# A change to a kernel

A Trainium2 kernel in Tile. Each change is traced through the code before it is run; then its result is given, and at the end why.

## The inputs

From the reference program:

~~~python
D_MODEL = 1024
BATCH = 1
SEQ = 256
DEPTH = 2
DEC_BATCH = 8
DEC_SEQ = 4
PAST_LEN = 2048
PAGE_SIZE = 128
CONV_CH = D_MODEL // 2
CONV_K = 31
RET_HEADS = 4
RET_DK = (D_MODEL // 2) // RET_HEADS
RET_DV = RET_DK
RET_QK = RET_HEADS * RET_DK
RET_WIDTH = RET_HEADS * RET_DV
MIX_WIDTH = CONV_CH + RET_WIDTH
MIX_IN = 2 * CONV_CH + 2 * RET_QK + 2 * RET_WIDTH
RET_CHUNK = 128
ROPE_BASE = 10000.0
D_FF = 4 * D_MODEL
N_MEM = 256
CA_HEADS = 4
CA_HEAD_DIM = D_MODEL // CA_HEADS
EPS = 1e-6
GN_EPS = 1e-5
kernel_name = "hymba_conformer_retnet_decoder_step"
F32 = jnp.float32
_drawn_inputs = setup_inputs
def setup_inputs(seed: int = 0) -> dict:
    key = jax.random.key(seed)
    ks = iter(jax.random.split(key, 40))
    def nrm(shape, scale):
        return jax.random.normal(next(ks), shape, F32) * scale
    def gain(shape):
        return 1.0 + 0.05 * jax.random.normal(next(ks), shape, F32)
    return {
        "x_prompt": nrm((BATCH, SEQ, D_MODEL), 1.0),
        "x_sample": nrm((DEC_BATCH, DEC_SEQ, D_MODEL), 1.0),
        "state_conv": nrm((DEPTH, DEC_BATCH, CONV_K - 1, CONV_CH), 0.5),
        "state_ret": nrm((DEPTH, DEC_BATCH, RET_HEADS, RET_DK, RET_DV), 0.3),
        "cache_mem_k": nrm((DEPTH, DEC_BATCH, N_MEM, CA_HEADS, CA_HEAD_DIM), 1.0),
        "cache_mem_v": nrm((DEPTH, DEC_BATCH, N_MEM, CA_HEADS, CA_HEAD_DIM), 1.0),
        "mem_prompt": nrm((BATCH, N_MEM, D_MODEL), 1.0),
        "g_ffn1": gain((DEPTH, D_MODEL)),
        "w1_ffn1": nrm((DEPTH, D_MODEL, D_FF), D_MODEL ** -0.5),
        "w3_ffn1": nrm((DEPTH, D_MODEL, D_FF), D_MODEL ** -0.5),
        "w2_ffn1": nrm((DEPTH, D_FF, D_MODEL), D_FF ** -0.5),
        "g_mix": gain((DEPTH, D_MODEL)),
        "w_in": nrm((DEPTH, D_MODEL, MIX_IN), D_MODEL ** -0.5),
        "conv_w": nrm((DEPTH, CONV_K, CONV_CH), CONV_K ** -0.5),
        "conv_b": nrm((DEPTH, CONV_CH), 0.02),
        "conv_ln_g": gain((DEPTH, CONV_CH)),
        "conv_ln_b": nrm((DEPTH, CONV_CH), 0.02),
        "ret_gn_g": gain((DEPTH, RET_HEADS, RET_DV)),
        "w_out": nrm((DEPTH, MIX_WIDTH, D_MODEL), MIX_WIDTH ** -0.5),
        "g_ca": gain((DEPTH, D_MODEL)),
        "g_mem": gain((DEPTH, D_MODEL)),
        "w_cq": nrm((DEPTH, D_MODEL, D_MODEL), D_MODEL ** -0.5),
        "w_ck": nrm((DEPTH, D_MODEL, D_MODEL), D_MODEL ** -0.5),
        "w_cv": nrm((DEPTH, D_MODEL, D_MODEL), D_MODEL ** -0.5),
        "w_co": nrm((DEPTH, D_MODEL, D_MODEL), D_MODEL ** -0.5),
        "g_ffn2": gain((DEPTH, D_MODEL)),
        "w1_ffn2": nrm((DEPTH, D_MODEL, D_FF), D_MODEL ** -0.5),
        "w3_ffn2": nrm((DEPTH, D_MODEL, D_FF), D_MODEL ** -0.5),
        "w2_ffn2": nrm((DEPTH, D_FF, D_MODEL), D_FF ** -0.5),
        "g_final": gain((D_MODEL,)),
    }
def setup_inputs(seed=0):
    import zlib
    import numpy as np
    out = dict(_drawn_inputs(seed))
    spreads = {}
    factors = {'conv_ln_b': 5.187, 'g_ca': 8.0}
    for name, (base, spread) in spreads.items():
        noise = np.random.default_rng([zlib.crc32(name.encode()), seed]).standard_normal(out[name].shape)
        drawn = base * np.exp(spread * noise) if base else spread * noise
        out[name] = __import__('jax').numpy.asarray(drawn.astype(out[name].dtype))
    for name, factor in factors.items():
        out[name] = (out[name] * factor).astype(out[name].dtype)
    return out
~~~

## The kernel

This version passes the check below. Parts that the changes do not touch are left out, as marked.

~~~python
from contextlib import ExitStack
import numpy as np
import concourse.bass as bass
import concourse.tile as tile
from concourse import mybir
from concourse._compat import with_exitstack
F32 = mybir.dt.float32
F32R = mybir.dt.float32r
AF = mybir.ActivationFunctionType
ALU = mybir.AluOpType
AX = mybir.AxisListType
PSUM = bass.MemoryType.PSUM
PASSES = [(e, u, w) for e in range(2) for u, w in ((0, 0), (1, 0), (0, 1))]
L = 2
NP = 256
NS = 32
NT = NP + NS
NB = 8
PAST = 2048
EPS = 1e-6
GN_EPS = 1e-5
CONV_K = 31
CA_SCALE = 256.0 ** -0.5
V_FFN1, V_MIX, V_CA, V_MEM, V_FFN2 = 0, 8, 16, 24, 32
V_CW, V_CB, V_LG, V_LB, V_GN = 40, 164, 168, 172, 176
NV = 180
WARM = 10
def _log_gamma():
    return np.log1p(-np.exp2(-5.0 - np.arange(4, dtype=np.float32))).astype(np.float32)
def _constants():
# ... lines 31 to 33 left out
    pos = np.concatenate(
        [np.arange(NP, dtype=np.float32), np.tile(PAST + np.arange(4, dtype=np.float32), NB)]
# ... lines 36 to 59 left out
    bmask = np.tile(b[:, None] == np.arange(NB)[None], (4, 1))
# ... lines 61 to 64 left out
    at, o = {}, 0
    for k, v in parts.items():
        at[k] = (o, v.shape[1])
# ... lines 68 to 70 left out
def trunk_kernel(ctx: ExitStack, tc: tile.TileContext, d, o, cat):
    nc = tc.nc
    V, S, P, G = nc.vector, nc.scalar, nc.tensor, nc.gpsimd
    gamma4 = [float(np.float32(np.exp(4.0 * float(g)))) for g in _log_gamma()]
    def pool(name, bufs, **kw):
        return ctx.enter_context(tc.tile_pool(name=name, bufs=bufs, **kw))
    const = pool("const", 1)
    xp = pool("xp", 1)
    rawp = pool("rawp", 5)
# ... lines 80 to 88 left out
    def page(shape, dt=F32):
        t = pgp.tile(shape, dt, tag="pg", name="pg")
        return t
    def tmp(shape=(128, NT), dt=F32):
        t = tmpp.tile(list(shape), dt, tag="tmp", name="tmp")
        return t
    def small(n):
        t = smallp.tile([128, n], F32, tag="small", name="small")
        return t
    def mm_bank():
        t = psm.tile([128, 512], F32, tag="mm", name="mm")
        return t
    def sm_bank():
        t = pss.tile([128, 512], F32, tag="sm", name="sm")
        return t
    def conv_bank():
        t = psc.tile([128, 512], F32, tag="cv", name="cv")
        return t
    def later(n):
        return tc.high_priority(offset=-n)
    def sooner(n):
        return tc.high_priority(offset=n)
    def tt(out, a, b, op):
        return V.tensor_tensor(out=out, in0=a, in1=b, op=op)
    def act(out, in_, func=AF.Copy, **kw):
        return S.activation(out=out, in_=in_, func=func, **kw)
    ncst = sum(w for _, w in cat.values())
    cst = const.tile([128, ncst], F32, name="cst")
    vec = const.tile([128, L * NV + 8], F32, name="vec")
    ones = const.tile([128, 128], F32, name="ones")
    epst = const.tile([128, 1], F32, name="epst")
    def C(name, a=0, n=None, rows=slice(0, 128)):
        off, w = cat[name]
        return cst[rows, off + a:off + (w if n is None else a + n)]
    def vcol(l, base, k):
        i = l * NV + base + k
        return vec[:, i:i + 1]
    def ident(n=128):
        return C("ident", 0, n, slice(0, n))
    tiles = []
    first = {}
    TAP_LATER = 500
    for l in range(L):
        for name, src, kind in (
            [("w13a", d["w13"][2 * l], "split"), ("w2a", d["w2"][2 * l], "split"),
             ("win", d["win"][l], "pool"), ("wck", d["wsq"][l, 1], "pool"),
             ("wcv", d["wsq"][l, 2], "split"), ("wout", d["wsq"][l, 0], "split"),
             ("wcq", d["wsq"][l, 3], "split"), ("wco", d["wsq"][l, 4, 0:1], "split"),
             ("vv", d["vv"][l], "raw"), ("wco1", d["wsq"][l, 4, 1:4], "split"),
             ("w13b", d["w13"][2 * l + 1], "split"), ("w2b", d["w2"][2 * l + 1], "split")]
        ):
            first[l, name] = len(tiles)
            for i in range(src.shape[0]):
                tiles.append((src[i], kind))
    NTL = len(tiles)
    raw, his, los = {}, {}, {}
    splits = [i for i, t in enumerate(tiles) if t[1] != "raw"]
    state = dict(load=0, hi=0, lo=0)
    raw_done = set()
    split_done = set()
    def pump(max_split=NTL):
        moved = True
        while moved:
            moved = False
            j = state["load"]
            if j < NTL and (j < 5 or (j - 5) in raw_done):
                t = rawp.tile([128, 2048], F32, tag="raw", name="raw")
                for sl in HEAD if j == 0 else pieces(1):
                    nc.sync.dma_start(out=t[:, sl], in_=tiles[j][0][:, sl])
                    if j == 0 and sl.start:
                        load_x(nc.sync)
                raw[j] = t
                if j == 2:
                    nc.sync.dma_start(out=vec, in_=d["vec"])
                if j == 6:
                    memt.extend(mem_load(p, nc.sync) for p in range(2))
                if j == 8:
                    nc.sync.dma_start(out=cst, in_=d["cst_tab"])
                state["load"] += 1
                moved = True
            n = state["hi"]
            if n < min(len(splits), max_split) and splits[n] in raw and (n < 3 or splits[n - 3] in split_done):
                t = hip.tile([128, 2048], F32R, tag="hi", name="hi")
                for sl in HEAD if n == 0 else pieces(4 if n == 1 else 2):
                    hi_ins[n] = act(t[:, sl], raw[splits[n]][:, sl])
                his[splits[n]] = t
                state["hi"] += 1
                moved = True
            n = state["lo"]
            if n < state["hi"] and (n < 2 or splits[n - 2] in split_done):
                i = splits[n]
                t = lop.tile([128, 2048], F32R, tag="lo", name="lo")
                on_pool = tiles[i][1] == "pool"
                for sl in HEAD if n == 0 else pieces(4 if on_pool or n == 1 else 2):
                    lo_ins[n] = (G if on_pool else V).tensor_tensor(
                        out=t[:, sl], in0=raw[i][:, sl], in1=his[i].bitcast(F32)[:, sl],
                        op=ALU.subtract)
                los[i] = t
                raw_done.add(i)
                raw.pop(i)
                state["lo"] += 1
                moved = True
    HEAD = [slice(0, 256), slice(256, 768), slice(768, 1280), slice(1280, 2048)]
    hi_ins, lo_ins = {}, {}
    def pieces(n):
        w = 2048 // n
        return [slice(w * q, w * q + w) for q in range(n)]
    def retire(i):
        if tiles[i][1] != "raw":
            split_done.add(i)
            his.pop(i)
            los.pop(i)
        else:
            raw_done.add(i)
            raw.pop(i)
        pump()
    def mm_pass(ps, w, i, col, k, x, start, stop):
        sl = slice(k * 256 + col * 128, k * 256 + col * 128 + 128)
        P.matmul(ps, lhsT=w[i][:, sl], rhs=x[k // 4][:, k % 4, :], start=start, stop=stop)
    def mm3(ps, i, col, k, xh, xl, start, stop):
        mm_pass(ps, his, i, col, k, xh, start, False)
        mm_pass(ps, los, i, col, k, xh, False, False)
        mm_pass(ps, his, i, col, k, xl, False, stop)
    proj_banks = []
    def proj(i, xh, xl, late=0, outer=False, spare=False, mid=None):
        pa, pb = (sm_bank(), sm_bank()) if spare else (mm_bank(), mm_bank())
        proj_banks[:] = [pa, pb]
        ps = (pa[:, :NT], pb[:, :NT])
        n = 8 - late
        order = ([(c, q) for q in range(n) for c in range(2)] if outer
                 else [(c, q) for c in range(2) for q in range(n)])
        for col, q in order:
            if mid and (col, q) == (0, 6):
                mid()
            mm3(ps[col], i, col, q, xh, xl, q == 0, q == 7)
        for q in range(n, 8):
            for col in range(2):
                mm_pass(ps[col], his, i, col, q, xh, False, False)
                mm_pass(ps[col], los, i, col, q, xh, False, False)
        for col in range(2):
            for q in range(n, 8):
                mm_pass(ps[col], his, i, col, q, xl, False, q == 7)
        return ps
    def rsqrt_from(ps, scale, n=NT, out=None):
        y, t = tmp(), tmp()
        act(y[:, :n], ps, AF.Abs_reciprocal_sqrt, scale=scale)
        tt(t[:, :n], y[:, :n], y[:, :n], ALU.mult)
        V.scalar_tensor_tensor(out=t[:, :n], in0=ps, scalar=-0.5 * scale, in1=t[:, :n],
                               op0=ALU.mult, op1=ALU.mult)
        V.scalar_tensor_tensor(out=out, in0=t[:, :n], scalar=1.5, in1=y[:, :n],
                               op0=ALU.add, op1=ALU.mult)
    def norm_scale(xh, xl, k, g):
        hi, lo = xh[k // 4][:, k % 4, :], xl[k // 4][:, k % 4, :]
        act(hi, X[:, k, :], AF.Copy, scale=g)
        V.scalar_tensor_tensor(out=lo, in0=X[:, k, :], scalar=g, in1=hi.bitcast(F32),
                               op0=ALU.mult, op1=ALU.subtract)
    def norm_chunk(xh, xl, acc, k, g):
        norm_scale(xh, xl, k, g)
        square_chunk(acc, X[:, k, :], k)
    def square_chunk(acc, src, k, n=NT):
        if isinstance(acc, list) and k == 7:
            t = tmp()
            act(t[:, :n], src, AF.Square)
            acc.append(t)
            return
        if isinstance(acc, list):
            acc = acc[0]
        if k == 0:
            act(acc[:, :n], src, AF.Square)
            return
        t = tmp()
        act(t[:, :n], src, AF.Square)
        return add_square(acc[:, :n], t[:, :n], k, 1024)
    def add_square(acc, t, k, width):
        if k == 1:
            V.scalar_tensor_tensor(out=acc, in0=acc, scalar=EPS * width / 128, in1=t,
                                   op0=ALU.add, op1=ALU.add)
        else:
            return tt(acc, acc, t, ALU.add)
    def new_rs():
        t = rsp.tile([128, NT], F32, tag="rs", name="rs", bufs=2)
        return t
    def rms_finish(acc, n=NT, out=None):
        b = sm_bank()
        P.matmul(b[:, :n], lhsT=ones, rhs=acc[:, :n], start=True, stop=True)
        rs = out if out is not None else new_rs()
        rsqrt_from(b[:, :n], 1.0 / 1024, n, rs[:, :n])
        return rs
    def new_xg():
        return [page([128, 4, NT], F32R) for _ in range(2)], [page([128, 4, NT], F32R) for _ in range(2)]
    def new_acc():
        t = rsp.tile([128, NT], F32, tag="acc", name="acc", bufs=2)
        return t
    def mem_load(p, q):
        t = page([128, 4, NP])
        q.dma_start(out=t, in_=d["memT"][:, 4 * p:4 * p + 4, :])
        return t
    memt = []
    def mem_squares():
        macc = new_acc()
        for kk in range(8):
            square_chunk(macc, memt[kk // 4][:, kk % 4, :], kk, NP)
        memt[:] = [macc]
    def ffn(l, which, xh, xl, acc, nxt):
        i0 = first[l, "w13" + which]
        gh, gl = [], []
        rs = None
        lead = l == 0 and which == "a"
        def gated(f, ps):
            t1, t3 = tmp(), tmp()
            tt(t1, ps[0], rs, ALU.mult)
            act(t1, t1, AF.Silu)
            out = tt(t3, ps[1], rs, ALU.mult)
            if lead and f == 2:
                with tc.issue_after(held[1].ins):
                    retire(i0 + f)
            elif not lead or f > 2:
                retire(i0 + f)
            if f % 4 == 0:
                gh.append(page([128, 4, NT], F32R))
                gl.append(page([128, 4, NT], F32R))
            tt(t3, t3, t1, ALU.mult)
            hi, lo = gh[-1][:, f % 4, :], gl[-1][:, f % 4, :]
            act(hi, t3)
            tt(lo, t3, hi.bitcast(F32), ALU.subtract)
            return out
        held, got = [], []
        for f in range(32):
            i = i0 + f
            early = lead and f == 2
            ps = proj(i, xh, xl, late=2 if f == 0 else 0, outer=f == 0 or lead and f == 1, spare=early,
                      mid=(lambda: got.append(rms_finish(acc))) if early else None)
            if lead and f < 2:
                held.append(ps)
                if f == 0:
                    retire(i)
                    with tc.issue_after(hi_ins[2].ins), tc.issue_after(lo_ins[2].ins), sooner(400):
                        for k in range(8):
                            tail = square_chunk(acc, X[:, k, :], k)
                        act(small(1), epst, AF.Abs_reciprocal_sqrt)
                else:
                    with tc.issue_after(tail.ins):
                        retire(i)
                continue
            if f == 0:
                rs = rms_finish(acc)
            if early:
                rs = got[0]
                for e in range(2):
                    held[e] = gated(e, held[e])
            if lead:
                if f == 8:
                    mem_squares()
                if f == 10:
                    macc = memt.pop()
                    rms_finish(macc, NP, mrs)
                    b = sm_bank()
                    for mc in range(2):
                        P.matmul(b[:, mc:mc + 1], lhsT=macc[:, 128 * mc:128 * mc + 128],
                                 rhs=ones[:, 0:1], start=True, stop=True)
                    rsqrt_from(b[:, 0:2], 1.0 / 1024, 2, mrt)
            gated(f, ps)
        i0 = first[l, "w2" + which]
        nh, nl = (None, None) if nxt is None else new_xg()
        nacc = new_acc() if nxt is not None else [new_acc()]
        for c in range(4):
            pa, pb = mm_bank(), mm_bank()
            ps = (pa[:, :NT], pb[:, :NT])
            for r in range(4):
                i = i0 + 4 * c + r
                for col in range(2):
                    for k in range(8):
                        mm3(ps[col], i, col, k, gh[2 * r:2 * r + 2], gl[2 * r:2 * r + 2],
                            r == 0 and k == 0, r == 3 and k == 7)
                if r < 3:
                    retire(i)
            for col in range(2):
                k = 2 * c + col
                V.scalar_tensor_tensor(out=X[:, k, :], in0=ps[col], scalar=0.5, in1=X[:, k, :],
                                       op0=ALU.mult, op1=ALU.add)
                if nxt is None:
                    square_chunk(nacc, X[:, k, :], k)
                    act(X[:, k, :], X[:, k, :], AF.Copy, scale=vec[:, L * NV + k:L * NV + k + 1])
                else:
                    norm_chunk(nh, nl, nacc, k, nxt(k))
            retire(i)
            if nxt is None and c == 2:
                act(small(1), X[:, 5, 0:1], AF.Abs_reciprocal_sqrt)
        return nh, nl, nacc
    def mixing(l, xh, xl, acc):
# ... lines 379 to 386 left out
        O = page([128, 8, 128])
        st = {}
        def glu(c, ps):
            t, g = ps[0], tmp()
            tt(g, ps[1], st["rs"], ALU.mult)
            act(g, g, AF.Sigmoid)
            tt(t, t, st["rs"], ALU.mult)
            tt(uP[:, c, 30:286], t[:, :NP], g[:, :NP], ALU.mult)
            tt(uS[:, c, :, 30:34], t[:, NP:].rearrange("p (b l) -> p b l", b=NB),
               g[:, NP:].rearrange("p (b l) -> p b l", b=NB), ALU.mult)
        def conv_sample(c, bank):
            w = bank[:, NT:NT + 32]
            act(w[:, 0:CONV_K], vec[:, l * NV + V_CW + 31 * c:l * NV + V_CW + 31 * c + CONV_K])
            pr = page([128, NB, 4, CONV_K])
            u = uS[:, c, :, 0:4]
            win = bass.AP(u.tensor, u.offset, [u.ap[0], (34, NB), (1, 4), (1, CONV_K)])
            wb = bass.AP(w.tensor, w.offset, [w.ap[0], (0, NB), (0, 4), (1, CONV_K)])
            tt(pr, wb, win, ALU.mult)
            ys = y[:, c, NP:NT]
            V.tensor_reduce(out=ys.rearrange("p (b l) -> p b l", b=NB), in_=pr, axis=AX.X, op=ALU.add)
# ... lines 407 to 430 left out
        def rot(ps, dst):
            b = sm_bank()[:, :NT]
            act(b[0:64, :], ps[64:128, :])
            act(b[64:128, :], ps[0:64, :])
            tt(dst, ps, st["cr"], ALU.mult)
            tt(b, b, st["sr"], ALU.mult)
            tt(dst, b, dst, ALU.add)
        def qk(h, ps):
            q, k = tmp(), tmp()
            rot(ps[0], q)
            rot(ps[1], k)
            act(ksam[:, h, :], k[:, NP:])
            act(qsam[:, h, :], q[:, NP:])
            G.tensor_tensor(out=qdz[:, h, :].rearrange("p (b s) -> p b s", s=36)[:, :, 0:4],
                            in0=q[:, NP:].rearrange("p (b l) -> p b l", l=4),
                            in1=C("qds", 32 * h, 32).rearrange("p (b l) -> p b l", l=4), op=ALU.mult)
            kq[h] = (q, k)
        def vg(h, ps):
            v, g = tmp(), tmp()
            tt(v, ps[0], st["rs"], ALU.mult)
            tt(g, ps[1], st["rs"], ALU.mult)
            act(sg[:, h, :], g, AF.Silu)
            act(vsam[:, h, :], v[:, NP:])
            vh[h] = v
        def rA(h):
            q, k = kq.pop(h)
            tp, sc = sm_bank(), sm_bank()
# ... lines 458 to 467 left out
            rp[h] = pg
        def rB(h):
            v = vh.pop(h)
            tp = sm_bank()
            for c in range(2):
                sl = slice(128 * c, 128 * c + 128)
                P.transpose(tp[:, sl], v[:, sl], ident())
            act(rp[h][:, 256:512], tp[:, 0:256])
        def rC(h):
            pg = rp.pop(h)
            ob = sm_bank()
# ... lines 479 to 490 left out
        bs = rsp.tile([128, 9, 6], F32, tag="bs", name="bs")
        mv9 = rsp.tile([128, 9, 2], F32, tag="mv9", name="mv9")
        def rS0():
            stk = st["stk"] = page([128, 2, 4, 96], F32R)
            ks = tmp([128, 4, NS])
            G.tensor_tensor(out=ks, in0=ksam, in1=C("kds").rearrange("p (h t) -> p h t", h=4), op=ALU.mult)
            for n, src in enumerate((ks, vsam)):
                hi = stk[:, n, :, 0:32]
                act(hi, src)
                act(stk[:, n, :, 64:96] if n else stk[:, n, :, 32:64], src)
                G.tensor_tensor(out=stk[:, n, :, 32:64] if n else stk[:, n, :, 64:96], in0=src,
                                in1=hi.bitcast(F32), op=ALU.subtract)
# ... lines 503 to 525 left out
        def rS2():
# ... lines 527 to 536 left out
            OS = tmp([128, 128])
# ... lines 538 to 540 left out
        def rS3(e):
            for h in range(4):
                b = sm_bank()
                for n in range(2):
                    P.matmul(b[:, 256 * n:256 * n + 256], lhsT=st["kt"][:, 128 * h:128 * h + 128],
                             rhs=st["ve"][2 * e + n][0:96, :, h, :], start=True, stop=True)
                t = s0[h][:, 4 * e:4 * e + 4, :].rearrange("p b v -> p (b v)")
                V.scalar_tensor_tensor(out=t, in0=t, scalar=gamma4[h], in1=b,
                                       op0=ALU.mult, op1=ALU.add)
                if e == 1:
                    G.dma_start(out=o["rets"][l, h], in_=s0[h])
        def gn():
# ... lines 553 to 565 left out
            for n in range(9):
                t = O[:, n, :] if n < 8 else st["OS"]
                act(t, t, AF.Identity, scale=r[:, n:n + 1], bias=nm[:, n:n + 1])
        mh, ml = [None] * 2, [None] * 2
        def gate():
            mh[1], ml[1] = page([128, 4, NT], F32R), page([128, 4, NT], F32R)
            sb = sm_bank()
            P.transpose(sb[:, 0:128], st["OS"], ident())
            for e in range(2):
                b = sm_bank()
                for n in range(4):
                    P.transpose(b[:, 128 * n:128 * n + 128], O[:, 4 * e + n, :], ident())
                for h in (2 * e, 2 * e + 1):
                    t = sg[:, h, :]
                    V.scalar_tensor_tensor(out=t[:, :NP], in0=b[:, 256 * (h % 2):256 * (h % 2) + 256],
                                           scalar=vcol(l, V_GN, h), in1=t[:, :NP],
                                           op0=ALU.mult, op1=ALU.mult)
                    V.scalar_tensor_tensor(out=t[:, NP:], in0=sb[:, 32 * h:32 * h + 32],
                                           scalar=vcol(l, V_GN, h), in1=t[:, NP:],
                                           op0=ALU.mult, op1=ALU.mult)
                    act(mh[1][:, h, :], t)
                    tt(ml[1][:, h, :], t, mh[1][:, h, :].bitcast(F32), ALU.subtract)
        def c1():
            b = sm_bank()
            for c in range(4):
                act(y[:, c, NP:], y[:, c, NP:], AF.Identity, bias=vcol(l, V_CB, c))
            ya, yb = tmp(), tmp()
            tt(ya, y[:, 0, :], y[:, 1, :], ALU.add)
            tt(yb, y[:, 2, :], y[:, 3, :], ALU.add)
            tt(ya, ya, yb, ALU.add)
            P.matmul(b[:, :NT], lhsT=ones, rhs=ya, start=True, stop=True)
            mu = tmp()
            act(mu, b[:, :NT], AF.Copy, scale=1.0 / 512)
            for c in range(4):
                tt(y[:, c, :], y[:, c, :], mu, ALU.subtract)
                t = tmp()
                act(t, y[:, c, :], AF.Square)
                if c:
                    add_square(sq, t, c, 512)
                else:
                    sq = t
            st["sq"] = sq
        def c2():
            b = sm_bank()
            P.matmul(b[:, :NT], lhsT=ones, rhs=st["sq"], start=True, stop=True)
            r = tmp()
            rsqrt_from(b[:, :NT], 1.0 / 512, NT, r)
            mh[0], ml[0] = page([128, 4, NT], F32R), page([128, 4, NT], F32R)
            for c in range(4):
                t = y[:, c, :]
                tt(t, t, r, ALU.mult)
                act(t, t, AF.Silu, scale=vcol(l, V_LG, c), bias=vcol(l, V_LB, c))
                V.tensor_copy(out=mh[0][:, c, :], in_=t)
                tt(ml[0][:, c, :], t, mh[0][:, c, :].bitcast(F32), ALU.subtract)
        mn = [None] * 4
        def mem(p):
            st["mem", p] = mem_load(p, nc.scalar)
        def memn(p):
            t = st.pop(("mem", p))
            for kk in range(4 * p, 4 * p + 4):
                if kk % 2 == 0:
                    mn[kk // 2] = page([128, 2, 2, NP], F32R)
                g, src = vcol(l, V_MEM, kk), t[:, kk - 4 * p, :]
                hi, lo = mn[kk // 2][:, kk % 2, 0, :], mn[kk // 2][:, kk % 2, 1, :]
                act(hi, src, AF.Copy, scale=g)
                V.scalar_tensor_tensor(out=lo, in0=src, scalar=g, in1=hi.bitcast(F32),
                                       op0=ALU.mult, op1=ALU.subtract)
        mk, mv, cvb = [None] * 2, [None] * 2, [None] * 2
        def ck_tile(n):
            i = first[l, "wck"] + n
            if n % 2 == 0:
                mk[n // 2] = page([128, 4, NP])
            for col in range(2):
                b = mm_bank()
                for kk in range(8):
                    sl = slice(kk * 256 + col * 128, kk * 256 + col * 128 + 128)
                    m = mn[kk // 2][:, kk % 2]
                    P.matmul(b[:, :NP], lhsT=his[i][:, sl], rhs=m[:, 0, :], start=kk == 0, stop=False)
                    P.matmul(b[:, :NP], lhsT=his[i][:, sl], rhs=m[:, 1, :], start=False, stop=False)
                    P.matmul(b[:, :NP], lhsT=los[i][:, sl], rhs=m[:, 0, :], start=False, stop=kk == 7)
                c = 2 * n + col
                tt(mk[c // 4][:, c % 4, :], b[:, :NP], mrs, ALU.mult)
            retire(i)
            if n % 2:
                G.dma_start(out=o["memk"][l, n // 2], in_=mk[n // 2])
        def cv_tile(n):
            i, cb = first[l, "wcv"] + n, n // 2
            for mc in range(2):
# ... lines 654 to 658 left out
                for e in range(4):
                    kk, sl = 4 * (n % 2) + e, slice(e * 512, e * 512 + 512)
                    mh_, ml_ = (mn[kk // 2][:, kk % 2, u, 128 * mc:128 * mc + 128] for u in range(2))
                    P.matmul(b, lhsT=mh_, rhs=his[i][:, sl], start=kk == 0, stop=False)
                    P.matmul(b, lhsT=ml_, rhs=his[i][:, sl], start=False, stop=False)
                    P.matmul(b, lhsT=mh_, rhs=los[i][:, sl], start=False, stop=kk == 7)
                if n % 2:
                    act(mv[mc][:, 512 * cb:512 * cb + 512], b, AF.Copy, scale=mrt[:, mc:mc + 1])
# ... lines 667 to 669 left out
                    G.dma_start(out=o["memv"][l, 128 * mc:128 * mc + 128, :], in_=mv[mc])
        def load_s0():
            for h in range(4):
                t = page([128, NB, 128])
                G.dma_start(out=t, in_=d["s0"][l, h])
                s0.append(t)
        def u_out():
            G.dma_start(out=o["convp"][l], in_=uP[:, :, 256:286])
            for c in range(4):
                G.dma_start(out=o["convs"][l, :, c], in_=uS[:, c, :, 4:34])
        def at(f, *a):
            return lambda: f(*a)
        steps = {
            4: [u_out], 5: [at(mem, 0), at(mem, 1)], 6: [at(rA, 0)], 7: [at(rB, 0)],
            8: [at(rC, 0), at(rA, 1)], 9: [at(rB, 1), at(memn, 0)], 10: [at(rC, 1), at(rA, 2), at(memn, 1)],
            11: [rS0, at(rB, 2), load_s0], 12: [at(rC, 2), at(rA, 3)], 13: [at(rB, 3), rS1],
            14: [at(rC, 3), rS2], 15: [gn], 16: [at(rS3, 0), c1], 17: [gate], 18: [at(rS3, 1), c2],
        }
        for n in range(20):
            if n < 12:
                i = i0 + n
                ps = proj(i, xh, xl, late=2 if n == 0 else 0)
                if n == 0:
                    st["rs"] = rs = rms_finish(acc)
                    st["cr"], st["sr"] = misc[:, 0:NT], misc[:, NT:2 * NT]
                    tt(st["cr"], C("cos"), rs, ALU.mult)
                    tt(st["sr"], C("sin"), rs, ALU.mult)
                if n < 4:
                    glu(n, ps)
                    bank = proj_banks[0]
                    with later(TAP_LATER):
                        conv_sample(n, bank)
                        if n % 2:
                            for f in conv_prompt(n - 1):
                                f()
                elif n % 2 == 0:
                    qk((n - 4) // 2, ps)
                else:
                    vg((n - 4) // 2, ps)
                retire(i)
            elif n < 16:
                ck_tile(n - 12)
            else:
                cv_tile(n - 16)
            for s in steps.get(n, ()):
# ... lines 715 to 719 left out
        for n in range(0, 4, 2):
            pair = []
            for e in range(2):
                pa, pb = mm_bank(), mm_bank()
                pair.append((pa[:, :NT], pb[:, :NT]))
            for ks in (range(4, 8), range(4)):
                for e in range(2):
# ... lines 727 to 738 left out
    def load_k(l, h):
        kt[h] = [page([128, 4, NP]) for _ in range(4)]
        for e in range(4):
            G.dma_start(out=kt[h][e], in_=d["kT"][l, h, e])
    def cross(l, xh, xl, acc, mk, mv, nxt):
        i0 = first[l, "wcq"]
        qs, ms, vs, ps_ = {}, {}, {}, {}
        qz = [page([128, 4, NT]) for _ in range(2)]
        for p in range(2):
            G.memset(qz[p], 0.0)
        pp = [None] * 2
        sc = sm_bank()
        def softmax(s3, p3, n):
            mx, sm = small(n), small(n)
            V.reduce_max(out=mx, in_=s3, axis=AX.X)
            V.tensor_scalar(out=mx, in0=mx, scalar1=-CA_SCALE, scalar2=None, op0=ALU.mult)
            for e in range(n):
                act(p3[:, e, :], s3[:, e, :], AF.Exp, scale=CA_SCALE, bias=mx[:, e:e + 1],
                    accum_out=sm[:, e:e + 1])
            rc = small(n)
            V.reciprocal(out=rc, in_=sm)
            for e in range(n):
                V.tensor_scalar(out=p3[:, e, :], in0=p3[:, e, :], scalar1=rc[:, e:e + 1],
                                scalar2=None, op0=ALU.mult)
        def split_into(src, part, whole):
            hi, lo = whole[:, part, :], whole[:, slice(part.start + 2, part.stop + 2), :]
            act(hi, src)
            tt(lo, src, hi.bitcast(F32), ALU.subtract)
        def split_mk(h):
            ms[h] = page([128, 4, NP], F32R)
            split_into(mk[h // 2][:, 2 * (h % 2):2 * (h % 2) + 2, :], slice(0, 2), ms[h])
        def split_mv(h):
            vs[h] = page([128, 4, NP], F32R)
            for mc in range(2):
                split_into(mv[mc][:, None, 256 * h:256 * h + 256], slice(mc, mc + 1), vs[h])
        def s_sample(h):
            for g in range(2):
                for dc in range(2):
                    c = 2 * h + dc
                    for r in range(4):
                        a = 36 * (4 * g + r) - 4 * g
                        P.matmul(sc[32 * r:32 * r + 32, :NP], lhsT=qz[c // 4][:, c % 4, a:a + 32],
                                 rhs=kt[h][2 * dc + g][:, r, :], start=h == 0 and g == 0 and dc == 0,
                                 stop=h == 3 and g == 1 and dc == 1, tile_position=(0, 32 * r))
            kt.pop(h)
        def s_prompt(h):
            b = sm_bank()
            for lt in range(2):
                for n, (dc, u, w) in enumerate(PASSES):
                    P.matmul(b[:, 256 * lt:256 * lt + 256],
                             lhsT=qs[h][:, 2 * u + dc, 128 * lt:128 * lt + 128],
                             rhs=ms[h][:, 2 * w + dc, :], start=n == 0, stop=n == 5)
            if h % 2 == 0:
                pp[h // 2] = page([128, 4, NP])
            softmax(b.rearrange("p (t m) -> p t m", t=2), pp[h // 2][:, 2 * (h % 2):2 * (h % 2) + 2, :], 2)
        rs = None
        for n in range(4):
            i = i0 + n
            ps = proj(i, xh, xl, late=2 if n == 0 else 0)
            if n == 0:
                rs = rms_finish(acc)
            for col in range(2):
                c = 2 * n + col
                if col == 0:
                    qs[n] = page([128, 4, NP], F32R)
                q = tmp()
                tt(q[:, :NP], ps[col][:, :NP], rs[:, :NP], ALU.mult)
                split_into(q[:, None, :NP], slice(col, col + 1), qs[n])
                tt(qz[c // 4][:, c % 4, :].rearrange("p (b s) -> p b s", s=36)[:, :, 8 * n:8 * n + 4],
                   ps[col][:, NP:].rearrange("p (b l) -> p b l", l=4),
                   rs[:, NP:].rearrange("p (b l) -> p b l", l=4), ALU.mult)
            retire(i)
            split_mk(n)
            if n:
                s_prompt(n - 1)
                s_sample(n - 1)
            if 1 <= n:
                load_k(l, n + 1) if n < 3 else None
        psam = page([128, 1, NP])
        for h in range(2):
            split_mv(h)
        s_sample(3)
        with sooner(300):
            softmax(sc[:, :NP].rearrange("p (t m) -> p t m", t=1), psam, 1)
        s_prompt(3)
        pz = [page([128, 4, NT]) for _ in range(2)]
        for mc in range(2):
            G.memset(pz[mc], 0.0)
        ah, al = new_xg()
        def tr(h):
            b = mm_bank()
            for lt in range(2):
                for mc in range(2):
                    P.transpose(b[:, 256 * mc + 128 * lt:256 * mc + 128 * lt + 128],
                                pp[h // 2][:, 2 * (h % 2) + lt, 128 * mc:128 * mc + 128], ident())
            ps_[h] = page([128, 4, NP], F32R)
            split_into(b.rearrange("p (a b) -> p a b", a=2), slice(0, 2), ps_[h])
            if h > 1:
                split_mv(h)
        def pv(h):
            for dc in range(2):
                c = 2 * h + dc
                ob = mm_bank()
                for n, (mc, u, w) in enumerate(PASSES):
                    P.matmul(ob[:, :NP], lhsT=vs[h][:, 2 * u + mc, 128 * dc:128 * dc + 128],
                             rhs=ps_[h][:, 2 * w + mc, :], start=n == 0, stop=n == 5)
                hi = ah[c // 4][:, c % 4, :NP]
                act(hi, ob[:, :NP])
                tt(al[c // 4][:, c % 4, :NP], ob[:, :NP], hi.bitcast(F32), ALU.subtract)
        def tr_sample():
            tb = sm_bank()
            for mc in range(2):
                P.transpose(tb[:, 128 * mc:128 * mc + 128], psam[:, 0, 128 * mc:128 * mc + 128], ident())
            for mc in range(2):
                for g in range(2):
                    V.tensor_copy(
                        out=pz[mc].rearrange("p h (b s) -> p h b s", s=36)[:, :, 4 * g:4 * g + 4, 0:4],
                        in_=tb[:, 128 * mc:128 * mc + 128].rearrange(
                            "p (r h g l) -> p g h r l", r=4, h=4, g=2)[:, g])
        so = sm_bank()
        i0 = first[l, "vv"]
        def pv_sample(b):
            for mc in range(2):
                for h in range(4):
                    P.matmul(so[32 * h:32 * h + 32, :256], lhsT=pz[mc][:, h, 32 * b:32 * b + 32],
                             rhs=raw[i0 + b][:, 1024 * mc + 256 * h:1024 * mc + 256 * h + 256],
                             start=b == 0 and mc == 0, stop=b == NB - 1 and mc == 1,
                             tile_position=(0, 32 * h))
            retire(i0 + b)
        def o_sample():
            sx = tmp([128, 256])
            act(sx, so[:, :256])
            tb = sm_bank()
            for dc in range(2):
                P.transpose(tb[:, 128 * dc:128 * dc + 128], sx[:, 128 * dc:128 * dc + 128], ident())
            for p in range(2):
                src = tb[:, 0:256].rearrange("p (d h t) -> p h d t", d=2, h=4)[:, 2 * p:2 * p + 2]
                hi = ah[p].rearrange("p (h d) t -> p h d t", d=2)[:, :, :, NP:]
                lo = al[p].rearrange("p (h d) t -> p h d t", d=2)[:, :, :, NP:]
                act(hi, src)
                tt(lo, src, hi.bitcast(F32), ALU.subtract)
        tr(0)
        tr(1)
        with sooner(300):
            tr_sample()
        tr(2)
# ... lines 885 to 889 left out
        pv(1)
        for b in range(5, 8):
            pv_sample(b)
        with later(40):
            pv(2)
        o_sample()
        with later(40):
            pv(3)
        nh, nl = new_xg()
        nacc = new_acc()
        for n in range(4):
            i = first[l, "wco1"] + n - 1 if n else first[l, "wco"]
            ps = proj(i, ah, al, late=2 if n == 0 else 0)
            for col in range(2):
                kk = 2 * n + col
                tt(X[:, kk, :], ps[col], X[:, kk, :], ALU.add)
                norm_chunk(nh, nl, nacc, kk, nxt(kk))
            retire(i)
        return nh, nl, nacc
    xg = xp.tile([128, 8 + 8 * NT], F32, name="X")
    X = xg[:, 8:].rearrange("p (k t) -> p k t", k=8)
    mrs = rsp.tile([128, NP], F32, tag="mrs", name="mrs")
    mrt = rsp.tile([128, 2], F32, tag="mrt", name="mrt")
    xq = [(0, 8 + NT), (8 + NT, 8 + 3 * NT), (8 + 3 * NT, 8 + 5 * NT), (8 + 5 * NT, 8 + 8 * NT)]
    def load_x(q):
        a, b = xq.pop(0)
        q.dma_start(out=xg[:, a:b], in_=d["xT"][:, a:b])
    load_x(nc.scalar)
    G.memset(ones, 1.0)
    G.memset(epst, GN_EPS)
    act(small(1), epst, AF.Silu)
    warm = sm_bank()
    for n in range(WARM):
        P.matmul(warm[:, 0:128], lhsT=ones, rhs=ones, start=True, stop=True)
    xh, xl = new_xg()
    acc = new_acc()
    pump(1)
    for k in range(8):
        norm_scale(xh, xl, k, xg[:, k:k + 1])
    pump()
    for l in range(L):
        xh, xl, acc = ffn(l, "a", xh, xl, acc, lambda k: vcol(l, V_MIX, k))
        xh, xl, acc, mk, mv = mixing(l, xh, xl, acc)
        xh, xl, acc = cross(l, xh, xl, acc, mk, mv, lambda k: vcol(l, V_FFN2, k))
        last = l == L - 1
        xh, xl, acc = ffn(l, "b", xh, xl, acc,
                          None if last else lambda k: vcol(l + 1, V_FFN1, k))
    b, rs = sm_bank(), new_rs()
    for n, t in enumerate(acc):
        P.matmul(b[:, :NT], lhsT=ones, rhs=t, start=n == 0, stop=n == len(acc) - 1)
    rsqrt_from(b[:, :NT], 1.0 / 1024, NT, rs)
    for n, (a, e) in enumerate(((0, 1), (1, 4), (4, 7), (7, 8))):
        tt(X[:, a:e, :], X[:, a:e, :], bass.AP(rs.tensor, rs.offset, [rs.ap[0], (0, e - a), (1, NT)]),
           ALU.mult)
        (S if n % 2 else nc.sync).dma_start(out=o["y"][:, a:e, :], in_=X[:, a:e, :])
_OUT = dict(
    y=(128, 8, NT), convp=(L, 128, 4, 30), convs=(L, 128, 4, NB, 30), retp=(L, 4, 128, 128),
    rets=(L, 4, 128, NB, 128), memk=(L, 2, 128, 4, NP), memv=(L, NP, 1024),
)
def _tiles(w, cols=256):
    *lead, kk, n = w.shape
    w = w.reshape(*lead, kk // 128, 128, n // cols, cols)
    nl = len(lead)
    w = w.transpose(*range(nl), nl + 2, nl + 1, nl, nl + 3)
    return w.reshape(*lead, n // cols, 128, -1)
def _fm(a):
    return a.reshape(-1, 8, 128).transpose(2, 1, 0)
# ... lines 957 to 971 left out
    def cols(v):
        return v.reshape(-1, 128).T
# ... lines 974 to 989 left out
def kernel(**inputs):
# ... lines 991 to 997 left out
    d = {
        k: nc.dram_tensor(k, v.shape, mybir.dt.from_np(v.dtype), kind="ExternalInput").ap()
        for k, v in arrays.items()
    }
    o = {k: nc.dram_tensor("o_" + k, s, F32, kind="ExternalOutput").ap() for k, s in _OUT.items()}
# ... lines 1003 to 1018 left out
~~~

## The check

Each version is built for the chip and then run in the instruction-level simulator with its race detector on. The run must end, and the outputs must be finite and agree with the reference within bounds. A version can fail by a data race, a semaphore race, a deadlock, NaN or inf, wrong values, a read of memory that it has not written, or a refusal by the build. The simulator fills memory that was never written with NaN and refuses most reads of bytes that still belong to an earlier tile. Tile gives a tile its slot at its first write; tiles of one tag take their slots in the order in which the code first writes them, while other ready work may be reordered; a deadlock over slots is found when the kernel is built. The race detector takes semaphore waits and drains, with what follows from them, as order. Queue order serves between TensorE's matmuls and transposes, except in the row-tile case below; on another engine it does not order a compute instruction's write after an earlier compute instruction's read, whatever the distance. It also counts as data races, when nothing orders them, two engines on one PSUM bank and 32-partition quadrant, reads included; two matmuls from different row tiles of one tiling mode into one bank and quadrant; and two Pool instructions in which different Q7 cores both read or both write the same 16 partitions, the cores being counted from each operand's start partition. A wait on an engine's compute instruction covers its earlier compute instructions. Most reads of SBUF or PSUM bytes last written under another tensor's name are refused, padding included.

## Change 1, to the kernel above

~~~diff
--- before.py
+++ after.py
@@ -116,6 +116,7 @@
     cst = const.tile([128, ncst], F32, name="cst")
     vec = const.tile([128, L * NV + 8], F32, name="vec")
     ones = const.tile([128, 128], F32, name="ones")
+    onesr = const.tile([128, 128], F32R, name="onesr")
     epst = const.tile([128, 1], F32, name="epst")
     def C(name, a=0, n=None, rows=slice(0, 128)):
         off, w = cat[name]
@@ -155,7 +156,7 @@
                 t = rawp.tile([128, 2048], F32, tag="raw", name="raw")
                 for sl in HEAD if j == 0 else pieces(1):
                     nc.sync.dma_start(out=t[:, sl], in_=tiles[j][0][:, sl])
-                    if j == 0 and sl.start:
+                    if j == 0 and sl.start > 256:
                         load_x(nc.sync)
                 raw[j] = t
                 if j == 2:
@@ -268,9 +269,19 @@
     def new_rs():
         t = rsp.tile([128, NT], F32, tag="rs", name="rs", bufs=2)
         return t
-    def rms_finish(acc, n=NT, out=None):
-        b = sm_bank()
-        P.matmul(b[:, :n], lhsT=ones, rhs=acc[:, :n], start=True, stop=True)
+    def sum_rows(acc, n=NT):
+        b, hi, lo = sm_bank(), tmp(dt=F32R), tmp(dt=F32R)
+        act(hi[:, :n], acc[:, :n])
+        tt(lo[:, :n], acc[:, :n], hi[:, :n].bitcast(F32), ALU.subtract)
+        P.matmul(b[:, :n], lhsT=onesr, rhs=hi[:, :n], start=True, stop=False)
+        P.matmul(b[:, :n], lhsT=onesr, rhs=lo[:, :n], start=False, stop=True)
+        return b
+    def rms_finish(acc, n=NT, out=None, split=True):
+        if split:
+            b = sum_rows(acc, n)
+        else:
+            b = sm_bank()
+            P.matmul(b[:, :n], lhsT=ones, rhs=acc[:, :n], start=True, stop=True)
         rs = out if out is not None else new_rs()
         rsqrt_from(b[:, :n], 1.0 / 1024, n, rs[:, :n])
         return rs
@@ -317,7 +328,7 @@
             i = i0 + f
             early = lead and f == 2
             ps = proj(i, xh, xl, late=2 if f == 0 else 0, outer=f == 0 or lead and f == 1, spare=early,
-                      mid=(lambda: got.append(rms_finish(acc))) if early else None)
+                      mid=(lambda: got.append(rms_finish(acc, split=False))) if early else None)
             if lead and f < 2:
                 held.append(ps)
                 if f == 0:
@@ -341,7 +352,7 @@
                     mem_squares()
                 if f == 10:
                     macc = memt.pop()
-                    rms_finish(macc, NP, mrs)
+                    rms_finish(macc, NP, mrs, split=False)
                     b = sm_bank()
                     for mc in range(2):
                         P.matmul(b[:, mc:mc + 1], lhsT=macc[:, 128 * mc:128 * mc + 128],
@@ -586,14 +597,13 @@
                     act(mh[1][:, h, :], t)
                     tt(ml[1][:, h, :], t, mh[1][:, h, :].bitcast(F32), ALU.subtract)
         def c1():
-            b = sm_bank()
             for c in range(4):
                 act(y[:, c, NP:], y[:, c, NP:], AF.Identity, bias=vcol(l, V_CB, c))
             ya, yb = tmp(), tmp()
             tt(ya, y[:, 0, :], y[:, 1, :], ALU.add)
             tt(yb, y[:, 2, :], y[:, 3, :], ALU.add)
             tt(ya, ya, yb, ALU.add)
-            P.matmul(b[:, :NT], lhsT=ones, rhs=ya, start=True, stop=True)
+            b = sum_rows(ya)
             mu = tmp()
             act(mu, b[:, :NT], AF.Copy, scale=1.0 / 512)
             for c in range(4):
@@ -606,8 +616,7 @@
                     sq = t
             st["sq"] = sq
         def c2():
-            b = sm_bank()
-            P.matmul(b[:, :NT], lhsT=ones, rhs=st["sq"], start=True, stop=True)
+            b = sum_rows(st["sq"])
             r = tmp()
             rsqrt_from(b[:, :NT], 1.0 / 512, NT, r)
             mh[0], ml[0] = page([128, 4, NT], F32R), page([128, 4, NT], F32R)
@@ -679,9 +688,10 @@
                 G.dma_start(out=o["convs"][l, :, c], in_=uS[:, c, :, 4:34])
         def at(f, *a):
             return lambda: f(*a)
+        early = {8: [at(rC, 0), at(rA, 1)], 10: [at(rC, 1), at(rA, 2)]}
         steps = {
             4: [u_out], 5: [at(mem, 0), at(mem, 1)], 6: [at(rA, 0)], 7: [at(rB, 0)],
-            8: [at(rC, 0), at(rA, 1)], 9: [at(rB, 1), at(memn, 0)], 10: [at(rC, 1), at(rA, 2), at(memn, 1)],
+            9: [at(rB, 1), at(memn, 0)], 10: [at(memn, 1)],
             11: [rS0, at(rB, 2), load_s0], 12: [at(rC, 2), at(rA, 3)], 13: [at(rB, 3), rS1],
             14: [at(rC, 3), rS2], 15: [gn], 16: [at(rS3, 0), c1], 17: [gate], 18: [at(rS3, 1), c2],
         }
@@ -694,6 +704,8 @@
                     st["cr"], st["sr"] = misc[:, 0:NT], misc[:, NT:2 * NT]
                     tt(st["cr"], C("cos"), rs, ALU.mult)
                     tt(st["sr"], C("sin"), rs, ALU.mult)
+                for f in early.get(n, ()):
+                    f()
                 if n < 4:
                     glu(n, ps)
                     bank = proj_banks[0]
@@ -750,7 +762,7 @@
         sc = sm_bank()
         def softmax(s3, p3, n):
             mx, sm = small(n), small(n)
-            V.reduce_max(out=mx, in_=s3, axis=AX.X)
+            top = V.reduce_max(out=mx, in_=s3, axis=AX.X)
             V.tensor_scalar(out=mx, in0=mx, scalar1=-CA_SCALE, scalar2=None, op0=ALU.mult)
             for e in range(n):
                 act(p3[:, e, :], s3[:, e, :], AF.Exp, scale=CA_SCALE, bias=mx[:, e:e + 1],
@@ -760,6 +772,7 @@
             for e in range(n):
                 V.tensor_scalar(out=p3[:, e, :], in0=p3[:, e, :], scalar1=rc[:, e:e + 1],
                                 scalar2=None, op0=ALU.mult)
+            return top
         def split_into(src, part, whole):
             hi, lo = whole[:, part, :], whole[:, slice(part.start + 2, part.stop + 2), :]
             act(hi, src)
@@ -815,11 +828,12 @@
             if 1 <= n:
                 load_k(l, n + 1) if n < 3 else None
         psam = page([128, 1, NP])
-        for h in range(2):
-            split_mv(h)
+        split_mv(0)
         s_sample(3)
         with sooner(300):
-            softmax(sc[:, :NP].rearrange("p (t m) -> p t m", t=1), psam, 1)
+            first_of = softmax(sc[:, :NP].rearrange("p (t m) -> p t m", t=1), psam, 1)
+        with tc.issue_after(first_of.ins):
+            split_mv(1)
         s_prompt(3)
         pz = [page([128, 4, NT]) for _ in range(2)]
         for mc in range(2):
@@ -899,7 +913,7 @@
         nacc = new_acc()
         for n in range(4):
             i = first[l, "wco1"] + n - 1 if n else first[l, "wco"]
-            ps = proj(i, ah, al, late=2 if n == 0 else 0)
+            ps = proj(i, ah, al, late=0 if n else 8)
             for col in range(2):
                 kk = 2 * n + col
                 tt(X[:, kk, :], ps[col], X[:, kk, :], ALU.add)
@@ -915,9 +929,11 @@
         a, b = xq.pop(0)
         q.dma_start(out=xg[:, a:b], in_=d["xT"][:, a:b])
     load_x(nc.scalar)
+    load_x(nc.scalar)
     G.memset(ones, 1.0)
     G.memset(epst, GN_EPS)
     act(small(1), epst, AF.Silu)
+    G.tensor_copy(out=onesr, in_=ones)
     warm = sm_bank()
     for n in range(WARM):
         P.matmul(warm[:, 0:128], lhsT=ones, rhs=ones, start=True, stop=True)
~~~

### Trace

1. Hunks in diff order.
 - `onesr`, a const tile [128,128] F32R (512 bytes per partition).
 - `sl.start > 256` changes which head pieces trigger `load_x(nc.sync)`.
 - `sum_rows`: one sm bank, two tmp tiles in F32R, two matmuls. `rms_finish` gains `split`.
 - The lead `mid` lambda and the `macc` call pass `split=False`.
 - `c1` and `c2` take their bank from `sum_rows`.
 - `early` moves `rC(0), rA(1)` and `rC(1), rA(2)` ahead of the consumers of `ps` at n = 8 and 10.
 - `softmax` returns its reduce_max. `split_mv(1)` moves behind it under `issue_after`.
 - The output projection in `cross` uses `late=0 if n else 8`.
 - A second `load_x(nc.scalar)` and `G.tensor_copy(out=onesr, in_=ones)` are added.

2. Are all pieces of X still loaded exactly once? `xq` has four entries. Two are popped by the scalar queue. `HEAD` starts are 0, 256, 768 and 1280, and `> 256` holds for 768 and 1280, so two more are popped. That makes four pops in list order and no pop from an empty list. The first two ranges cover columns 0 to 8+3*NT, and the other two cover the rest. The split of X into disjoint ranges is intact.

3. Is `onesr` written before it is read? `G.tensor_copy(out=onesr, in_=ones)` stands after `G.memset(ones, 1.0)` and before every `sum_rows`. The copy reads SBUF and writes SBUF, which is legal for Pool. Both instructions start at partition 0, so each Q7 core works on its own 16 partitions. The value 1.0 is exact in any reduced mantissa. Tile tracks the dependence through the tile.

4. Are the matmuls in `sum_rows` well formed? lhsT is F32R [128,128], and rhs is F32R [128,288] or narrower. The output of 288 fp32 columns is 1152 bytes, inside one bank of 2 KiB. `start=True` on the hi pass and `start=False` on the lo pass add hi and lo. `act` writes `hi[:, :n]`, and `tt` writes `lo[:, :n]` from `acc` and the bitcast of hi. Only those columns are read. The result holds acc as two parts, the same scheme as the weights. In `c1` the operand is `ya`, in `c2` it is `st["sq"]`, both [128,NT] tmp tiles. `rms_finish` never receives the list form of acc, because the list arises only where `nxt is None`, and that goes to the ending code.

5. Can the two extra tmp tiles block the slots? The tmp buffer count is in a left-out line. The passing code holds, at n=6, q and k of head 0, v of head 0, and q and k of head 1: five at once. In `c1` the live set at the lo write is OS, ya, hi and lo, with yb released after the add. Next come mu, sq and t, while hi and lo wait only for the two matmuls. In `c2` it is sq, hi and lo, then y and t, then r. None of these exceeds five. No cycle appears in the printed lines.

6. Does `early` call anything before its inputs exist? At n=8, `rC(0)` pops `rp[0]`, made by `rA(0)` at n=6 and completed by `rB(0)` at n=7. `rA(1)` pops `kq[1]`, made at n=6. At n=10, `rC(1)` uses `rp[1]` from n=8, filled by `rB(1)` at n=9, and `rA(2)` pops `kq[2]` from n=8. The dict keys 8 and 10 have lost those entries in `steps`, so nothing runs twice. `ps` stays in the two mm banks, while the printed calls here take sm banks. Parts of rA and rC are left out. Fewer tmp tiles overlap than before.

7. Does `issue_after(first_of.ins)` form a loop? `first_of` is a Vector reduce_max reading `sc`, which needs `s_sample(3)` and nothing of `split_mv(1)`. The added edges are on Vector's own queue. The page order becomes vs[0], psam, vs[1]. Outside `split_mv(1)` itself, `vs[1]` is first read in `pv(1)`, later in the code. No new read precedes its write.

8. Does `late=8` keep the accumulation group valid? In `proj`, `n = 8 - late = 0` for n=0 of the loop in `cross`. Then `outer` is False and `order = [(c, q) for c in range(2) for q in range(0)]` is empty. The only start flag in `proj` is `q == 0` passed to `mm3` in that loop, and it is never executed.

9. The remaining loops run by hand. First trip q=0, col=0: `mm_pass(ps[0], his, i, 0, 0, xh, False, False)`, then los, both with start False. Col 1 is the same. Middle trip q=4: all False. Last trip q=7: False. The final loop gives xl passes with start False and stop at q=7. So 24 matmuls per bank run and none clears the written-bits. With `late=2`, the old call had n=6, and q=0 went through `mm3` with start True. The old form was sound and this one is not.

10. What do the banks hold at that point? The call takes `mm_bank()` twice. The latest mm users are `tr(h)` and `pv(h)`. `pv` writes `ob[:, :NP]` with `start=n == 0`, so the bits of its bank are cleared, then set on columns 0 to 255. `act` and `tt` evacuate `ob` but do not alter the bits. The Trainium skill's PSUM page says that a group whose first matmul lacks `first_mm` accumulates onto what is there where the bit is set, and overwrites where it is clear. A bank last used by `pv` therefore leaves attention output in columns 0 to 255, and the new product is added to it. Columns 256 to 287 have clear bits and overwrite correctly.

11. Could every reused bank have clear bits instead? That would need a last user that left none set on columns 0 to 287. A bank last used by `tr` would qualify: each `P.transpose` starts afresh and clears the bank's bits, so after the last one they are set on columns 384 to 511 alone; but the four mm banks taken last before the projection are those of `pv(2)` and `pv(3)`. No printed memset or start clears the bits of a bank that `pv` used last before the projection.

12. Where does the stale sum go? `tt(X[:, kk, :], ps[col], X[:, kk, :], ALU.add)` adds it to residual chunks 0 and 1 for all 256 prompt tokens, in both layers. The stale terms are finite attention outputs of the same general scale as real contributions. X feeds ffn b, layer 1 and `y`, far above rounding error. Is it refused first as another tile's bytes? The matmul names `ps` as its destination, and its named reads are the weights and x. Later Vector reads find bytes written under the new tile. An ownership check on the hidden accumulate read is possible but is not shown. The order between the old readers and the new write comes from the slot release, so no race follows.

13. Weighing. Certain on every schedule: the first output projection tile has no start flag, and its banks carry set bits and old data. The load, `onesr`, `early` and `issue_after` changes close. The likeliest form is finite wrong values. A refusal of the stale read is the main alternative. The forecast is a failure by wrong values in `y` and in layer 1's outputs.

Verdict before the run: it gives wrong values (chance of passing: 4 in 100).

### Result

The version read memory that it had not written, or went out of bounds.

~~~text
RuntimeError: Attempt to read data for psum tensor mm_6152 (id: 194) accessed memory that's potentially conflicting with
  - mm_6102 (line 99, id: 189)
~~~

## Trying a fix

Steps 8 to 10 found it: `late=8` leaves the projection without a start. The tensor read is `mm_6152` (id 194), whose hidden accumulate meets bytes of `mm_6102` (id 189, line 99). The late high pass must start at `q == 0`.

~~~diff
--- before.py
+++ after.py
@@ -225,5 +225,5 @@
         for q in range(n, 8):
             for col in range(2):
-                mm_pass(ps[col], his, i, col, q, xh, False, False)
+                mm_pass(ps[col], his, i, col, q, xh, q == 0, False)
                 mm_pass(ps[col], los, i, col, q, xh, False, False)
         for col in range(2):
~~~

With `late=8` the first matmul of each of the two banks now clears the bits and overwrites all 288 columns; the other 23 add. Calls with `late=2` enter this loop at q = 6, so their flags stay as they were. No tile or instruction is added. The remaining risk is a race or a value fault elsewhere in change 1, which the stopped run did not reach; the traced steps show none. Chance of passing: 90 in 100.

The patched version passed the check.

The run confirms the cause: with `q == 0` as start on the high pass, the rest of change 1 passes as well, though no hunk was tested alone, and the patched version was not run on a chip. The patch cures the fault. It gives up neither an overlap nor a part of the change, adds no order, and leaves calls with `late=2` as they were.

## Why change 1 failed

A matmul without start adds wherever the written-bit is set, so it reads its destination. The check states the deciding rule: most reads of SBUF or PSUM bytes last written under another tensor's name are refused, as this one was. Before the change, `late=2` sent q = 0 through `mm3`, whose start cleared the bits of each bank first.

A chip would be harmed too. The Trainium skill's PSUM page says such a group accumulates onto old data where bits are set. `pv` sets them on columns 0 to 255, so from a bank that `pv` used last, stale attention output would enter `X` without an error (not run).

The trace in hindsight. The cause was found in steps 8 to 10; the kind of failure was missed in step 12. It says: "An ownership check on the hidden accumulate read is possible but is not shown." It was shown. The check states that most reads of SBUF or PSUM bytes last written under another tensor's name are refused and that the simulator refuses most reads of bytes that still belong to an earlier tile.

Step 10 had already established that the bits are set and that the matmul adds to the old contents, which is a read of its destination. Joining the two gives a refusal at an early matmul of the group, before `tt(X[:, kk, :], ps[col], X[:, kk, :], ALU.add)` can carry a wrong value into `X`.

Step 13 then ranked wrong values first, although the refusal is met earlier.

To carry over. When a change alters how an accumulation group is ordered or divided between loops, run the loops at the new extreme argument and find the one matmul that carries start. If none does in a reused bank whose written-bits are set, count the first matmul as a read of the earlier tile's bytes: this checker refuses it before any wrong value reaches an output.
